# A change to a kernel

A Trainium2 kernel in raw Bass. Each change is traced through the code before it is run; then its result is given, and at the end why.

## The inputs

From the reference program:

~~~python
D_MODEL = 1024
BATCH = 1
SEQ = 256
DEPTH = 2
F32 = jnp.float32
EPS = 1e-6
NEG = -1e30
FORCE = 1e9
D_MIX = D_MODEL
D_LRU = D_MIX // 4
D_ATT = D_MIX // 2
D_CONV = D_MIX - D_LRU - D_ATT
LRU_BLOCKS = 4
LRU_BW = D_LRU // LRU_BLOCKS
LRU_CONV_W = 4
LRU_C = 8.0
HEAD_DIM = 64
N_HEADS = D_ATT // HEAD_DIM
N_KV = 2
GQA = N_HEADS // N_KV
KV_W = N_KV * HEAD_DIM
ROPE_THETA = 10000.0
CMP_LEN = 32
CMP_STRIDE = 16
CMP_HID = 256
SLC_LEN = 64
SLC_TOPN = 16
WINDOW = 512
Q_BLOCK = 128
CONV_K = 31
MOE_GROUPS = 4
MOE_EXPERTS = 4
MOE_TOPK = 2
MOE_HID = 512
IN_SIZES = [D_LRU, D_LRU, D_ATT, KV_W, KV_W, KV_W, KV_W, KV_W, KV_W, 3 * N_HEADS, 2 * D_CONV]
IN_COLS = sum(IN_SIZES)
kernel_name = 'hybrid_rglru_nsa_conformer_hmoe_adaln'
~~~

The reference program's inputs, by name, type and shape:

~~~text
x: float32 [1, 256, 1024]
c: float32 [1, 1024]
positions: int32 [1, 256]
ada_w: float32 [2, 1024, 6144]
ada_b: float32 [2, 6144]
norm1_g: float32 [2, 1024]
norm2_g: float32 [2, 1024]
w_in: float32 [2, 1024, 2328]
lru_conv_w: float32 [2, 4, 256]
lru_conv_b: float32 [2, 256]
lru_wa: float32 [2, 4, 64, 64]
lru_ba: float32 [2, 256]
lru_wx: float32 [2, 4, 64, 64]
lru_bx: float32 [2, 256]
lru_lambda: float32 [2, 256]
cmp_k_w1: float32 [2, 2048, 256]
cmp_k_w2: float32 [2, 256, 64]
cmp_v_w1: float32 [2, 2048, 256]
cmp_v_w2: float32 [2, 256, 64]
cmp_pos_k: float32 [2, 32, 64]
cmp_pos_v: float32 [2, 32, 64]
cnv_dw_w: float32 [2, 31, 256]
cnv_dw_b: float32 [2, 256]
cnv_ln_g: float32 [2, 256]
cnv_ln_b: float32 [2, 256]
out_norm_g: float32 [2, 1024]
w_out: float32 [2, 1024, 1024]
moe_rg_w: float32 [2, 1024, 4]
moe_rg_b: float32 [2, 4]
moe_re_w: float32 [2, 4, 1024, 4]
moe_re_b: float32 [2, 4, 4]
moe_w_gate: float32 [2, 4, 4, 1024, 512]
moe_w_up: float32 [2, 4, 4, 1024, 512]
moe_w_down: float32 [2, 4, 4, 512, 1024]
final_norm_g: float32 [1024]
~~~

## The kernel

This version passes the check below. Parts that the changes do not touch are left out, as marked.

~~~python
import numpy as np
import concourse.bass as bass
from concourse import mybir
from contextlib import ExitStack
P = 128
D = 1024
S = 256
TT = S // P
L = 2
KD = D // P
D_LRU, D_ATT, D_CONV = 256, 512, 256
HD, NH, NKV = 64, 8, 2
# ... lines 13 to 21 left out
CH = 512
# ... lines 23 to 26 left out
NC6 = 6 * D
# ... lines 28 to 38 left out
PARAM, NPARAM = layout([("n1g", KD), ("n2g", KD), ("adab", 4 * KD), ("lcw", 2 * LRU_W), ("lcb", 2), ("ba", 2),
# ... lines 40 to 97 left out
    def loop(self, turn, per):
        self.turn, self.per, self.start = turn, per, dict(self.n)
    def end(self, turns):
        for name, n in self.n.items():
            if n != self.start.get(name, 0):
                assert n - self.start.get(name, 0) == self.per[name], (name, n - self.start.get(name, 0))
                self.n[name] += (turns - 1) * self.per[name]
        self.turn = None
PASS_SEMS = ("act_full", "act_free", "dve_full", "dve_free", "dve_steps", "sel_ready", "ys_ready", "hi_ready",
             "lo_ready", "split_free", "operand_hi", "xg_ready")
TURNS = {"act_full": 2, "act_free": NE + 2, "dve_full": 2 + NE + 1 + 4, "dve_free": 2 + NE + NE + 1 + 4,
         "dve_steps": 6, "sel_ready": 1, "ys_ready": 1, "hi_ready": 4 * 3 * NE, "lo_ready": 4 * 3 * NE,
         "split_free": 4 * 3 * NE, "operand_hi": NE + 1, "xg_ready": 1}
TURNS["act_jobs"], TURNS["dve_jobs"] = TURNS["act_free"], TURNS["dve_free"]
SEMS = ("consts", "c_in", "x_in", "late_in", "sc_ready", "bias_row", "acc_ready", "acc_read", "modcols", "norm_root", "xn_ready",
        "conv_sum", "conv_sq", "conv_sd", "conv_ln", "conv_silu", "conv_sq2", "lru_conv", "lru_at", "lru_q",
        "lru_root", "lru_sq", "rope_ready", "gate_th", "cmp_s", "cmp_p", "s_ready", "p_ready", "pT_read",
        "o_free", "att_ss", "att_root", "att_n", "y_ready", "lg_ready", "lg_exp", "top_d", "top_exp",
        "routed", "lam_a", "lam_e", "lam_w", "lam_ln", "angle", "trig", "x_done", "act_steps", "gain_in",
        "out_ready", "stored", "pool_steps")
# ... lines 118 to 124 stand in the diff
TURN = len(GROUP) // NSLOT
def place(l, name):
    c = BEFORE[l] + (HEADS[l].index(name) if name in HEADS[l] else len(HEADS[l]) + GROUP.index(name))
    return c % NSLOT, c // NSLOT
def build(nc, d, out):
    f32, i32, f32r = mybir.dt.float32, mybir.dt.int32, mybir.dt.float32r
    ALU, ACT, X = mybir.AluOpType, mybir.ActivationFunctionType, mybir.AxisListType.X
    ctx = ExitStack()
    with ctx:
        def sb(name, shape, dt=f32):
            return ctx.enter_context(nc.sbuf_tensor(name, shape, dt))
        def sems(names, prefix=""):
            return {n: ctx.enter_context(nc.semaphore(prefix + n)) for n in names}
        ring = [sb(f"ring{i}", [P, SLOT]) for i in range(NSLOT)]
        const = sb("const", [P, NCONST])
        param = [sb(f"param{l}", [P, NPARAM]) for l in range(L)]
        x = sb("x", [P, TT, D])
        xn = sb("xn", [P, TT, D])
        hT = sb("hT", [P, KD, S])
        yT = sb("yT", [P, KD, S])
        acc = sb("acc", [P, 3, D])
        grow = sb("grow", [P, D])
# ... lines 147 to 166 left out
        wh = [sb(f"wh{i}", [P, QT], f32r) for i in range(NQ)]
        wl = [sb(f"wl{i}", [P, QT], f32r) for i in range(NQ)]
        xgh, xgl = (sb(name, [P, KD, P], f32r) for name in ("xgh", "xgl"))
        hidTh, hidTl = ([sb(f"{name}{i}", [P, FH], f32r) for i in range(2)] for name in ("hidTh", "hidTl"))
        cacc = sb("cacc", [P, 2, S])
        lamb = sb("lamb", [P, L, 6])
        ltmp = sb("ltmp", [P, L, 12])
        mx = sb("mx", [P, NH, 4])
        sums = sb("sums", [P, TT, 3, NH])
        coef = sb("coef", [P, TT, 3, NH])
        cmx = sb("cmx", [P, NH])
        we = sb("we", [P, TT, NE])
        rt = sb("rt", [P, 256])
        flag = sb("flag", [1, 2], i32)
        sel = sb("sel", [P, TT, P])
        selT = sb("selT", [P, TT, P])
        wslot = sb("wslot", [P, NE])
        gcur = sb("gcur", [P, 8])
        arena = sb("arena", [P, 3072])
        silu = [arena[:, 0:512], arena[:, 512:1024]]
# ... lines 187 to 193 stand in the diff
        otmp = hT[:, 6:8, :].rearrange("p a b -> p (a b)")
        scmp = hT[:, 4, 0:NH * NCMP]
        pcT = hT[:, 5, 0:P]
        xc, thr, thi, av = (xn[:, i // 2, 512 * (i % 2):512 * (i % 2) + 512].rearrange("p (a b) -> p a b", a=2)
                            for i in range(4))
        tv = yT[:, 2:4, :]
        cu, cth, csq = (arena[:, 512 * i:512 * (i + 1)].rearrange("p (a b) -> p a b", a=2) for i in range(3))
        crs, crs2 = arena[:, 1536:1792], arena[:, 1792:2048]
        vcT = arena[:, 2048:2304]
        glg = arena[:, 2304:2816].rearrange("p (a b) -> p a b", a=2)
        lrs = arena[:, 2816:3072]
        ropa, ropb = arena[:, 0:512], arena[:, 512:1024]
        blkG = arena[:, 0:2 * LP * NKV * NCMP].rearrange("p (v k h n) -> p v k h n", v=2, k=LP, h=NKV)
        bank = [ctx.enter_context(nc.psum_tensor(f"bank{i}", [P, 512], f32)) for i in range(8)]
        opsum = bank[6:8]
        q = sems(SEMS + PASS_SEMS)
        second = [sems(PASS_SEMS, f"second{l}_") for l in range(L)]
        loaded = [ctx.enter_context(nc.semaphore(f"loaded{i}")) for i in range(NSLOT)]
        loaded2 = [[ctx.enter_context(nc.semaphore(f"second{l}_loaded{i}")) for i in range(3)] for l in range(L)]
        def C(name, rows=P):
# ... lines 214 to 237 left out
        def _(pe):
            n = Waits()
            mm = nc.tensor.matmul
            def proj_ch(b, l, name, c0, tiles, at=0):
                w = k3(slot_of(l, name)[:, :], KD) if name != "win" else \
                    k3(slot_of(l, name)[:, 0:KD * (C_WIN[1] - C_WIN[0])], KD)
                for i in range(tiles):
                    for k in range(KD):
                        last = mm(b[:, at + i * S:at + (i + 1) * S], w[:, k, c0 + i * P:c0 + (i + 1) * P],
                                  hT[:, k, :], start=(k == 0), stop=(k == KD - 1))
                return last
            def proj_tok(b, l, name, c0, width):
                w = k3(slot_of(l, name)[:, :], KD) if name != "win" else \
                    k3(slot_of(l, name)[:, 0:KD * (C_WIN[1] - C_WIN[0])], KD)
                for t in range(TT):
                    for k in range(KD):
                        last = mm(b[:, t * width:(t + 1) * width], hT[:, k, t * P:(t + 1) * P],
                                  w[:, k, c0:c0 + width], start=(k == 0), stop=(k == KD - 1))
                return last
            def arrived(l, name):
                s, before = place(l, name)
                pe.wait_ge(loaded[s], 16 * (before + 1))
            def job(which, key, m, n, signalled):
                full, free = which + "_full", which + "_free"
                pe.wait_ge(m[free], n(free))
                if signalled:
                    n(full)
                    written[key] = full, n.n[full]
                k = n.n[free]
                drained[key] = free, k + 3
                bank_of[key] = abank(k) if which == "act" else dbank(k)
                return bank_of[key]
            def act_job(*key, m=q, n=n, signalled=True):
                return job("act", key, m, n, signalled)
            def dve_job(*key, m=q, n=n, signalled=True):
                return job("dve", key, m, n, signalled)
            def wait_drained(*key, m=q, n=n):
# ... lines 275 to 286 stand in the diff
                    last = mm(b[:, :], ones, acc[:, (6 * l + part) % 3, h * CH:(h + 1) * CH], start=True, stop=False)
                    if h:
                        last.then_inc(q["acc_read"], 1)
                    last = mm(b[:, :], C("ones", 1), brow[part][:, h * CH:(h + 1) * CH], start=False, stop=True)
                    last.then_inc(q["act_full"], 1)
            def rows_to_hT(l, norm):
                pe.wait_ge(q["xn_ready"], n("xn_ready"))
                for j in range(KD // 2):
                    b = act_job("hT", l, norm, j) if j % 2 == 0 else dve_job("hT", l, norm, j)
                    for i in range(2):
                        for t in range(TT):
                            last = nc.tensor.transpose(b[:, i * S + t * P:i * S + (t + 1) * P],
                                                       xn[:, t, 2 * j + i:D:KD], ident)
                    last.then_inc(q["act_full" if j % 2 == 0 else "dve_full"], 1)
                wait_drained("hT", l, norm, 2)
                wait_drained("hT", l, norm, 3)
            def sum_rows(b, src, last_sem):
                for ct in range(2):
                    last = mm(b[:, 0:S], ones, src[:, ct, :], start=(ct == 0), stop=(ct == 1))
# ... lines 306 to 355 left out
            def gather(m, n, l, kind):
                pe.wait_ge(m["sel_ready"], n("sel_ready"))
                for ks in GATHER:
                    ring_of, name = (dve_job, "dve_full") if ks is GATHER[-1] else (act_job, "act_full")
                    b = ring_of(kind, l, "gather", ks[0], m=m, n=n)
                    for i, k in enumerate(ks):
                        for t in range(TT):
                            last = mm(b[:, i * P:(i + 1) * P], xn[:, t, k:D:KD], sel[:, t, :],
                                      start=(t == 0), stop=(t == TT - 1))
                    last.then_inc(m[name], 1)
            def moe_pass(m, n, l, kind):
# ... lines 367 to 379 left out
                def quarter(products):
                    i = n.n.get("hi_ready", 0) % NQ
                    pe.wait_ge(m["hi_ready"], n("hi_ready"))
                    for w, part in ((wh[i], 0), (wh[i], 1), (wl[i], 0)):
                        if w is wl[i]:
                            pe.wait_ge(m["lo_ready"], n("lo_ready"))
                        for dst, left, c, start, stop in products:
                            last = mm(dst, left[part], w[:, c:c + CH], start=start and w is wh[i] and part == 0,
# ... lines 388 to 390 left out
                def up(c, e):
                    b = (adrain if c == "g" else vdrain)(c, e, signalled=False)
                    for i in range(4):
                        quarter([(b[:, :], (xgh[:, k, :], xgl[:, k, :]), (k % 2) * CH, k == 0, k == KD - 1)
# ... lines 395 to 402 left out
                def down(e):
                    wait_drained(kind, l, "hidT", e, m=m, n=n)
                    for j in range(FH // P):
                        left = tuple(part[e % 2][:, j * P:(j + 1) * P] for part in (hidTh, hidTl))
                        quarter([(opsum[h][:, :], left, h * CH, e == 0 and j == 0, e == NE - 1 and j == FH // P - 1)
# ... lines 408 to 430 left out
                for t in range(TT):
                    for h in range(2):
                        b = vdrain("scatter", t, h)
                        mm(b[:, :], selT[:, t, :], ys[:, h * CH:(h + 1) * CH], start=True, stop=True)\
                            .then_inc(m["dve_full"], 1)
            pe.wait_ge(q["consts"], 32)
            mod_cols(0, 0)
            mod_cols(0, 1)
            for l in range(L):
                rows_to_hT(l, 0)
# ... lines 441 to 462 left out
                    w = W(l, name).rearrange("p (a b) -> p a b", a=2)
                    for ct in range(2):
                        last = mm(b[:, ct * S:(ct + 1) * S], w[:, ct, :], xc[:, ct, :], start=True, stop=True)
                    last.then_inc(q["act_full"], 1)
                b = dve_job("conv_mean", l)
                pe.wait_ge(q["conv_sum"], n("conv_sum"))
                sum_rows(b, cacc, "dve_full")
                arrived(l, "win")
                proj_ch(act_job("kw", l), l, "win", 0, 1).then_inc(q["act_full"], 1)
                proj_tok(act_job("vwin", l), l, "win", P, P + 3 * NH).then_inc(q["act_full"], 1)
                used["head", l, "win"] = written["vwin", l]
                wait_drained("kw", l)
                for lo, hi in ((0, 2), (2, 4), (4, 6), (6, 7)):
                    b = dve_job("rope", l, lo)
                    mm(b[:, 0:(hi - lo) * S], C("rot"), raw[:, lo:hi, :], start=True, stop=True)\
                        .then_inc(q["dve_full"], 1)
                b = act_job("conv_sd", l)
                pe.wait_ge(q["conv_sq"], n("conv_sq"))
                sum_rows(b, csq, "act_full")
# ... lines 482 to 487 stand in the diff
                    b = act_job("kcat", l, h)
                    mm(b[:, :], dup[:, h, :], raw[:, 5:7, :], start=True, stop=True).then_inc(q["act_full"], 1)
                for h in range(NKV):
# ... lines 491 to 496 stand in the diff
                wait_drained("blk", l, 1)
                for kv, name in enumerate(("cmpk", "cmpv")):
                    b = act_job(name, l)
                    arrived(l, name)
                    w = k3(slot_of(l, name)[:, :], LP)
                    for m_ in range(2):
                        for k in range(LP):
                            last = mm(b[:, m_ * 32:m_ * 32 + NKV * NCMP], w[:, k, m_ * P:(m_ + 1) * P],
                                      blkG[:, kv, k, :, :].rearrange("p a b -> p (a b)"),
                                      start=(k == 0), stop=(k == LP - 1))
                    last.then_inc(q["act_full"], 1)
                    used["head", l, name] = written[name, l]
                wait_drained("cmpv", l)
                b = act_job("kcmp", l)
                w2 = W(l, "w2k").rearrange("p (a b) -> p a b", a=2)
                for m_ in range(2):
                    last = mm(b[:, 0:NKV * NCMP], w2[:, m_, :], hidc[:, 0, m_, :], start=(m_ == 0), stop=(m_ == 1))
                last.then_inc(q["act_full"], 1)
                b = dve_job("vcmp", l)
                w2 = W(l, "w2v").rearrange("p (a b) -> p a b", a=2)
                for h in range(NKV):
                    for m_ in range(2):
                        last = mm(b[0:NCMP, h * HD:(h + 1) * HD], hidc[:, 1, m_, h * NCMP:(h + 1) * NCMP],
                                  w2[:, m_, :], start=(m_ == 0), stop=(m_ == 1))
                last.then_inc(q["dve_full"], 1)
                b = dve_job("vblk", l)
                wait_drained("vcmp", l)
                rep = C("rep", NCMP).rearrange("p (a b) -> p a b", a=2)
# ... lines 525 to 544 stand in the diff
                    name = "out" + str(h)
                    arrived(l, name)
                    w = k3(slot_of(l, name)[:, :], KD)
                    for t in range(TT):
                        b = dve_job("out", l, h, t)
                        for k in range(KD):
                            last = mm(b[:, :], yT[:, k, t * P:(t + 1) * P], w[:, k, :],
# ... lines 552 to 562 stand in the diff
                    for k in range(KD):
                        last = mm(b[:, t * NR:(t + 1) * NR], hT[:, k, t * P:(t + 1) * P], w[:, k, :],
                                  start=(k == 0), stop=(k == KD - 1))
                last.then_inc(q["dve_full"], 1)
                b = dve_job("ranks", l)
                pe.wait_ge(q["lg_ready"], n("lg_ready"))
                oh = rt[:, 0:TT * NG].rearrange("p (t g) -> p t g", t=TT)
                mm(b[:, 0:NG], C("tri"), oh[:, 0, :], start=True, stop=True)
                mm(b[:, NG:2 * NG], ones, oh[:, 0, :], start=True, stop=False)
                mm(b[:, NG:2 * NG], C("tri"), oh[:, 1, :], start=False, stop=True)
                mm(b[:, 2 * NG:3 * NG], ones, oh[:, 0, :], start=True, stop=False)
                mm(b[:, 2 * NG:3 * NG], ones, oh[:, 1, :], start=False, stop=True).then_inc(q["dve_full"], 1)
                gather(q, n, l, "first")
                with pe.Fori(0, NG) as g:
                    n.loop(g, TURNS)
                    moe_pass(q, n, l, "loop")
                    n.end(NG)
                n("xg_ready")
                pe.wait_ge(q["routed"], l + 1)
                full = pe.value_load(flag[0:1, 0:1], min_val=0, max_val=1)
# ... lines 583 to 587 left out
        def _(act):
# ... lines 589 to 599 left out
            def evac(dst, src_cols=512, rows=P):
                b = full()
                return A(dst, b[0:rows, 0:src_cols], ACT.Copy).then_inc(q["act_free"], 1)
            def row_roots():
                for t in range(TT):
                    last = A(arena[:, t * D:(t + 1) * D], x[:, t, :], ACT.Square, accum_out=stat[:, t:t + 1])
                step(last)
                own()
                A(stat[:, 2:4], stat[:, 0:2], ACT.Sqrt, bias=C("eps"), scale=1.0 / D).then_inc(q["norm_root"], 1)
            def rows_to_hT(norm):
                act.wait_ge(q["modcols"], n("modcols"))
                for j in (0, 2):
                    b = full()
                    for i in range(2):
                        k = 2 * j + i
                        last = A(hT[:, k, :], b[:, i * S:(i + 1) * S], ACT.Identity,
                                 bias=cols[:, 2 * norm, k:k + 1], scale=amul[:, norm, k:k + 1])
                    last.then_inc(q["act_free"], 1)
# ... lines 618 to 677 left out
            for l in range(L):
# ... lines 679 to 681 left out
                rows_to_hT(0)
                if l == 0:
                    act.wait_ge(q["angle"], n("angle"))
                    A(sinT[:, :], arena[:, 0:S], ACT.Sin)
                    A(cosT[:, :], arena[:, S:2 * S], ACT.Sin).then_inc(q["trig"], 1)
# ... lines 687 to 690 left out
                evac(cu)
                b = full()
                A(cth, b[:, :], ACT.Tanh, scale=0.5).then_inc(q["act_free"], 1)
                evac(xlp[:, :, LRU_W - 1:])
                b = full()
                A(glg, b[:, :], ACT.Gelu_apprx_tanh).then_inc(q["act_free"], 1)
                evac(raw[:, 0:2, :])
                evac(raw[:, 2:4, :])
                evac(raw[:, 4:6, :])
                evac(vcT, S)
                evac(vslc[:, :, :], TT * P)
                for i, dst in enumerate((thr, thi)):
                    b = full()
                    for ct in range(2):
                        last = A(dst[:, ct, :], b[:, ct * S:(ct + 1) * S], ACT.Tanh,
                                 bias=lamb[:, l, 2 + 2 * i + ct:3 + 2 * i + ct], scale=0.5)
                    last.then_inc(q["act_free"], 1)
                own_drain()
                for ct in range(2):
                    A(av[:, ct, :], thr[:, ct, :], ACT.Exp, bias=lamb[:, l, ct:ct + 1], scale=lamb[:, l, ct:ct + 1])
                for ct in range(2):
                    last = A(tv[:, ct, :], thr[:, ct, :], ACT.Tanh, bias=lamb[:, l, ct:ct + 1],
                             scale=lamb[:, l, ct:ct + 1])
# ... lines 714 to 719 stand in the diff
                act.wait_ge(q["lru_q"], n("lru_q"))
                A(thr, thr, ACT.Sqrt, scale=-1.0).then_inc(q["lru_root"], 1)
                b = full()
# ... lines 723 to 728 stand in the diff
                for ct in range(2):
                    last = A(cacc[:, ct, :], cacc[:, ct, :], ACT.Silu, bias=W(l, "lnb")[:, ct:ct + 1],
                             scale=W(l, "lng")[:, ct:ct + 1])
# ... lines 732 to 746 stand in the diff
                    A(scmp, scmp, ACT.Exp, scale=HD ** -0.5).then_inc(q["cmp_p"], 1)
                    for i in range(NH + 2):
                        if i < NH:
                            act.wait_ge(q["s_ready"], n("s_ready"))
                            for ty in range(2):
                                seg = sp[i % 3][:, ty * S:ty * S + w]
                                last = A(seg, seg, ACT.Exp, bias=mx[:, i, 2 + ty:3 + ty],
                                         accum_out=sums[:, t, 1 + ty, i:i + 1])
                            last.then_inc(q["p_ready"], 1)
                        if i == 1:
                            evac(pcT[0:NH * NCMP, :], P, NH * NCMP)
                        if i >= 2 and i % 2 == 0:
                            h = (l * TT + t) * NH + i - 2
                            if h >= 3:
                                act.wait_ge(q["pT_read"], h - 2)
                            evac(pT[(i - 2) % 3][:, 0:2 * w], 2 * w)
                for t in range(TT):
                    act.wait_ge(q["att_ss"], n("att_ss"))
                    A(astat[:, t, 1:2], astat[:, t, 0:1], ACT.Sqrt, bias=C("eps"), scale=1.0 / D_ATT)\
                        .then_inc(q["att_root"], 1)
                act.dma_start(brow[5], d["ada_b"][l:l + 1, 5 * D:6 * D]).then_inc(q["bias_row"], 16)
                act.wait_ge(q["x_done"], n("x_done"))
                row_roots()
                rows_to_hT(1)
                evac(grow[:, 0:CH])
                evac(grow[:, CH:D])
# ... lines 773 to 795 left out
            act.wait_ge(*sem_at(q, written["cols", L - 1, 4]))
# ... lines 797 to 800 left out
        def _(vec):
# ... lines 802 to 809 left out
            def do(ins, name="dve_steps"):
                step(ins, name)
                own(name)
# ... lines 813 to 823 left out
            def modulation(part):
                for h in range(2):
                    name = "ada" + str(2 * part + h)
# ... lines 827 to 829 left out
                    dst = acc[:, part, h * CH:(h + 1) * CH]
                    do(ts(dst, w[:, 0, :], sc[:, 0:1], None, ALU.mult))
                    for k in range(1, KD):
                        sig = "acc_ready" if h and k == KD - 1 else "dve_steps"
                        do(V.scalar_tensor_tensor(dst, w[:, k, :], sc[:, k:k + 1], dst, ALU.mult, ALU.add), sig)
                    used["head", 0, name] = (sig, made.n[sig])
            def mod_cols(l, col):
                b = full()
                do(V.tensor_tensor(cols[:, col, :], b[:, 0:KD], W(l, "adab")[:, col * KD:(col + 1) * KD], ALU.add), "dve_free")
            def gain_cols(l, norm, name):
                do(V.scalar_tensor_tensor(amul[:, norm, :], cols[:, 2 * norm + 1, :], 1.0, W(l, name),
                                          ALU.add, ALU.mult), "modcols")
            def normalize_rows():
                wait("norm_root")
                do(V.reciprocal(stat[:, 4:6], stat[:, 2:4]))
                for t in range(TT):
                    do(ts(xn[:, t, :], x[:, t, :], stat[:, 4 + t:5 + t], None, ALU.mult),
                       "xn_ready" if t == TT - 1 else "dve_steps")
            def rows_to_hT(norm):
                for j in (1, 3):
                    b = full()
                    for i in range(2):
                        k = 2 * j + i
                        step(ts(hT[:, k, :], b[:, i * S:(i + 1) * S], amul[:, norm, k:k + 1],
                                cols[:, 2 * norm, k:k + 1], ALU.mult, ALU.add), "dve_free" if i else "dve_steps")
# ... lines 855 to 908 left out
            def select_tokens():
                do(ts(gcur[:, 1:3], gsel, gcur[:, 0:1], None, ALU.is_equal))
                do(V.tensor_tensor(gcur[:, 3:5], gcur[:, 1:3], own1, ALU.mult))
                for t in range(TT):
                    do(ts(sel[:, t, :], C("iota"), gcur[:, 3 + t:4 + t], None, ALU.is_equal),
                       "sel_ready" if t == TT - 1 else "dve_steps")
# ... lines 915 to 922 left out
                def do(ins, name="dve_steps"):
                    step(ins, name)
                    vec.wait_ge(m[name], made.now(name))
# ... lines 926 to 935 left out
            def moe_pass(m, n, made, l, kind):
# ... lines 937 to 972 left out
                if kind == "loop":
                    do(ts(gcur[:, 0:1], gcur[:, 0:1], 1.0, None, ALU.add))
                    do(ts(gcur[:, 1:3], gsel, gcur[:, 0:1], None, ALU.is_equal))
                    do(V.tensor_tensor(gcur[:, 3:5], gcur[:, 1:3], own1, ALU.mult))
                    for t in range(TT):
                        step(ts(sel[:, t, :], C("iota"), gcur[:, 3 + t:4 + t], None, ALU.is_equal),
# ... lines 979 to 994 left out
                for h in range(2):
                    step(V.tensor_tensor(ys[:, h * CH:(h + 1) * CH], opsum[h][:, :],
                                         grow[:, h * CH:(h + 1) * CH], ALU.mult), "ys_ready" if h else "dve_steps")
                for t in range(TT):
                    for h in range(2):
                        b = full()
                        dst = x[:, t, h * CH:(h + 1) * CH]
# ... lines 1002 to 1005 left out
            def tables():
                vec.wait_ge(q["late_in"], 16 * L)
# ... lines 1008 to 1012 left out
                ang, rnd, r2 = arena[:, 0:S], arena[:, 2 * S:3 * S], arena[:, S:2 * S]
# ... lines 1014 to 1017 left out
                for part in (C1, C2, C3):
                    do(V.scalar_tensor_tensor(ang, rnd, -part, ang, ALU.mult, ALU.add))
# ... lines 1020 to 1024 left out
                for l in range(L):
                    do(V.scalar_tensor_tensor(ltmp[:, l, 0:2], W(l, "lam"), -1.0, W(l, "lam"), ALU.mult, ALU.max), "lam_a" if l == L - 1 else "dve_steps")
# ... lines 1027 to 1037 left out
                for l in range(L):
# ... lines 1039 to 1051 left out
            mod_cols(0, 0)
            mod_cols(0, 1)
            gain_cols(0, 0, "n1g")
            for l in range(L):
                if l:
                    normalize_rows()
                rows_to_hT(0)
# ... lines 1059 to 1115 left out
                wait_drained("conv_sd", l)
                do(V.reciprocal(crs, crs))
                do(V.tensor_tensor(cacc[:, :, :], cacc[:, :, :], crs.unsqueeze(1).to_broadcast([P, 2, S]),
                                   ALU.mult), "conv_ln")
                gn = W(l, "gn")
                wait_drained("lru_rms", l)
                do(V.reciprocal(lrs, lrs))
                for ct in range(2):
                    do(V.scalar_tensor_tensor(yT[:, ct, :], xc[:, ct, :], gn[:, ct:ct + 1], lrs,
                                              ALU.mult, ALU.mult), "y_ready" if ct else "dve_steps")
                for h in range(NKV):
                    b = full()
                    for kv in range(2):
                        src = b[:, kv * S:(kv + 1) * S].rearrange("p (m s r) -> p m s r", s=CMP_STRIDE // 2, r=2)
                        pos = W(l, "posk" if kv == 0 else "posv")
                        for r in range(2):
                            lo, hi = r * HD, (r + 1) * HD
                            for a in range(2):
                                step(V.tensor_tensor(
                                    blkG[lo:hi, kv, 8 * a:8 * a + 8, h, :],
# ... lines 1136 to 1141 stand in the diff
                do(ts(gates[:, :, :, :], gates[:, :, :, :], 0.5, 0.5, ALU.mult, ALU.add))
                wait_drained("conv_rms", l)
                do(V.reciprocal(crs2, crs2))
                for ct in range(2):
                    do(V.scalar_tensor_tensor(yT[:, 6 + ct, :], cacc[:, ct, :], gn[:, 6 + ct:7 + ct], crs2,
                                              ALU.mult, ALU.mult), "y_ready" if ct else "dve_steps")
                b = full()
                do(V.tensor_copy(vcmp[:, :, :], b[0:NCMP, 0:NKV * HD].rearrange("p (a b) -> p a b", a=NKV)),
                   "dve_free")
                b = full()
# ... lines 1152 to 1160 stand in the diff
                    do(ts(oatt[t], oatt[t], astat[:, t, 2:3], None, ALU.mult), "att_n")
                for t in range(TT):
# ... lines 1163 to 1170 stand in the diff
                        b = full()
# ... lines 1172 to 1177 stand in the diff
                    return rt[:, lo:lo + TT * NG].rearrange("p (t g) -> p t g", t=TT)
                def tv2(lo):
                    return rt[:, lo:lo + TT]
                def bc(ap):
                    return ap.unsqueeze(2).to_broadcast([P, TT, NG])
                def row4(name):
                    return C(name).unsqueeze(1).to_broadcast([P, TT, NG])
                def first_max(scores, top, onehot, scratch, index):
                    do(V.tensor_reduce(top, scores, X, ALU.max))
                    do(V.tensor_tensor(scratch, scores, bc(top), ALU.is_ge))
# ... lines 1188 to 1196 stand in the diff
                                   W(l, "rb").unsqueeze(1).to_broadcast([P, TT, NR]), ALU.add), "dve_free")
                first_max(lg[:, :, 0:NG], tv2(48), tg(0), tg(50), gsel)
                do(V.tensor_tensor(tg(50), lg[:, :, 0:NG], bc(tv2(48)), ALU.subtract))
                do(V.tensor_copy(tg(180), tg(0)), "lg_ready")
                prod = rt[:, 80:112].rearrange("p (t g e) -> p t g e", t=TT, g=NG)
                for t in range(TT):
                    do(V.tensor_tensor(prod[:, t, :, :], lg[:, t, NG:].rearrange("p (g e) -> p g e", g=NG),
                                       tg(0)[:, t, :].unsqueeze(2).to_broadcast([P, NG, NE]), ALU.mult))
                    do(V.tensor_reduce(tg(72)[:, t, :], prod[:, t, :, :].rearrange("p g e -> p e g"), X, ALU.add))
                first_max(tg(72), tv2(112), tg(114), tg(188), tv2(196))
                do(V.scalar_tensor_tensor(tg(122), tg(114), NEG, tg(72), ALU.mult, ALU.add))
                first_max(tg(122), tv2(130), tg(132), tg(188), tv2(196))
                do(V.tensor_tensor(tv2(140), tv2(130), tv2(112), ALU.subtract), "top_d")
                b = full()
# ... lines 1211 to 1216 stand in the diff
                do(V.tensor_reduce(rt[:, 169:170], rt[:, 160:164], X, ALU.add))
                do(V.tensor_copy(flag[:, :], rt[0:1, 168:170]), "routed")
                wait("lg_exp")
                do(V.tensor_reduce(tv2(68), tg(60), X, ALU.add))
                do(V.reciprocal(tv2(170), tv2(68)))
                wait("top_exp")
                do(ts(tv2(144), tv2(142), 1.0, None, ALU.add))
                do(V.reciprocal(tv2(146), tv2(144)))
                do(V.tensor_tensor(tv2(148), tv2(142), tv2(146), ALU.mult))
                do(V.tensor_tensor(tg(114), tg(114), bc(tv2(146)), ALU.mult))
# ... lines 1227 to 1234 stand in the diff
                gather(q, n, made, l, "first")
                with vec.Fori(0, NG) as g:
                    n.loop(g, TURNS)
                    made.loop(g, TURNS)
                    moe_pass(q, n, made, l, "loop")
                    n.end(NG)
                    made.end(NG)
                more = vec.value_load(flag[0:1, 0:1], min_val=0, max_val=1)
                with vec.If(more > 0):
                    m2, made2 = second[l], Waits()
                    credits(m2)
                    made2("dve_free", 3)
                    def do2(ins, name="dve_steps"):
                        ins.then_inc(m2[name], 1)
                        vec.wait_ge(m2[name], made2(name))
                    do2(V.tensor_copy(gcur[:, 0:1], rt[:, 169:170]))
                    do2(ts(own1, own1, -float(P), None, ALU.add))
                    do2(ts(gcur[:, 1:3], gsel, gcur[:, 0:1], None, ALU.is_equal))
                    do2(V.tensor_tensor(gcur[:, 3:5], gcur[:, 1:3], own1, ALU.mult))
                    for t in range(TT):
                        do2(ts(sel[:, t, :], C("iota"), gcur[:, 3 + t:4 + t], None, ALU.is_equal),
# ... lines 1256 to 1259 left out
                do(V.memset(gcur[:, 0:1], 0.0), "x_done")
# ... lines 1261 to 1263 left out
            for t in range(TT):
                do(V.scalar_tensor_tensor(xn[:, t, :], x[:, t, :], stat[:, 4 + t:5 + t], acc[:, 1, :],
                                          ALU.mult, ALU.mult), "out_ready")
        @block.gpsimd
        def _(pool):
            made = Waits()
            made("acc_ready", 2)
            def do(ins, name="pool_steps"):
                ins.then_inc(q[name], 1)
                pool.wait_ge(q[name], made(name))
            def modulation(l, part, names, last_use):
                pool.wait_ge(*last_use)
                for h, (ring_l, name) in enumerate(names):
# ... lines 1277 to 1280 left out
                    do(add(w, w, sc[:, :].unsqueeze(2).to_broadcast([P, KD, CH]), ALU.mult))
                    do(add(w[:, 0:4, :], w[:, 0:4, :], w[:, 4:8, :], ALU.add))
                    do(add(w[:, 0:2, :], w[:, 0:2, :], w[:, 2:4, :], ALU.add))
                    sig = "acc_ready" if h else "pool_steps"
                    do(add(acc[:, (6 * l + part) % 3, h * CH:(h + 1) * CH], w[:, 0, :], w[:, 1, :], ALU.add), sig)
                    used["head", ring_l, name] = (sig, made.n[sig])
            pool.wait_ge(q["sc_ready"], 1)
            for l in range(L):
                for part in range(2, 6):
                    last_use = {2: ("acc_read", 2 * l), 3: written["cols", l, 0], 4: written["cols", l, 1],
                                5: ("acc_read", 2 * l + 1)}[part]
                    if part == 2 and l == 0:
                        last_use = ("sc_ready", 1)
                    modulation(l, part, [(l, "ada" + str(2 * part + h)) for h in range(2)], sem_at(q, last_use))
                if l < L - 1:
                    for part in range(2):
                        modulation(l + 1, part, [(l, "next" + str(2 * part + h)) for h in range(2)],
                                   sem_at(q, written["cols", l, 3 + part]))
        @block.sync
        def _(sync):
            def source(l, name):
# ... lines 1302 to 1304 left out
                if kind == "ada":
                    c = CH * int(name[3:])
                    return d["ada_w"][l].rearrange("(p k) n -> p k n", k=KD)[:, :, c:c + CH]
# ... lines 1308 to 1310 left out
                if kind == "out":
                    c = CH * int(name[3:])
                    return d["w_out"][l].rearrange("(k p) n -> p k n", p=P)[:, :, c:c + CH]
# ... lines 1314 to 1332 left out
            for l in range(1, L):
                sync.dma_start(param[l][:, :], d["params"][l]).then_inc(q["late_in"], 16)
            first, rest = GROUP[:NSLOT], GROUP[NSLOT:]
            for l in range(L):
# ... lines 1337 to 1370 left out
            for t in range(TT):
                sync.wait_ge(q["out_ready"], t + 1)
                sync.dma_start(out[0, t * P:(t + 1) * P, :], xn[:, t, :]).then_inc(q["stored"], 16)
            sync.wait_ge(q["stored"], 16 * TT)
INS = ("moe_w_gate", "moe_w_up", "moe_w_down", "ada_w", "ada_b", "w_in", "w_out", "cmp_k_w1", "cmp_v_w1", "x")
def kernel(**inputs):
# ... lines 1377 to 1384 left out
    params = np.zeros((L, P, NPARAM), np.float32)
    for l in range(L):
# ... lines 1387 to 1390 left out
        put("n2g", dcol(a["norm2_g"][l]))
        put("adab", np.concatenate([dcol(a["ada_b"][l, i * D:(i + 1) * D]) for i in (0, 1, 3, 4)], 1))
# ... lines 1393 to 1412 left out
        rw = np.concatenate([a["moe_rg_w"][l], a["moe_re_w"][l].transpose(1, 0, 2).reshape(D, NG * NE)], 1)
# ... lines 1414 to 1422 left out
    arrays["final_norm_g"] = np.ascontiguousarray(np.broadcast_to(a["final_norm_g"], (P, D)))
# ... lines 1424 to 1429 left out
    out = nc.dram_tensor("out", (1, S, D), mybir.dt.float32, kind="ExternalOutput").ap()
# ... lines 1431 to 1433 left out
~~~

## The check

Each version is built for the chip and then run in the instruction-level simulator with its race detector on. The run must end, and the outputs must be finite and agree with the reference within bounds. A version can fail by a data race, a semaphore race, a deadlock, NaN or inf, wrong values, a read of memory that it has not written, or a refusal by the build. The simulator fills memory that was never written with NaN and refuses most reads of bytes that still belong to an earlier tile.

## Change 1, to the kernel above

~~~diff
--- before.py
+++ after.py
@@ -118,7 +118,7 @@
 OWN = ("conv", "ada4", "lru", "ada5", "q", "kv", "win", "ada6", "ada7", "cmpk", "cmpv", "ada8", "ada9", "ada10",
        "ada11")
 HEADS = [(("ada0", "ada1", "ada2", "ada3") if l == 0 else ()) + OWN +
-         (("next0", "next1", "out0", "out1", "next2", "next3") if l < L - 1 else ("out0", "out1")) for l in range(L)]
+         (("next0", "next1", "next2", "next3", "out0", "out1") if l < L - 1 else ("out0", "out1")) for l in range(L)]
 GATHER = ((0, 1, 2), (3, 4, 5), (6, 7))
 GROUP = ("g0", "u0", "g1", "u1", "d0", "g2", "u2", "d1", "g3", "u3", "d2", "d3")
 BEFORE = [sum(len(HEADS[i]) + NG * len(GROUP) for i in range(l)) for l in range(L)]
@@ -187,7 +187,7 @@
         hid = [arena[:, 1024:1536], arena[:, 1536:2048]]
         xg = arena[:, 2048:3072].rearrange("p (k c) -> p k c", c=P)
         ys = raw[:, 0:4, :].rearrange("p a b -> p (a b)")
-        brow = {2: xn[0:1, 1, :], 5: arena[0:1, 2 * D:3 * D]}
+        brow = {2: hT[0:1, 0:4, :].rearrange("p a b -> p (a b)"), 5: arena[0:1, 2 * D:3 * D]}
         sp = [arena[:, 512 * i:512 * (i + 1)] for i in range(3)]
         pT = [arena[:, 1536 + 512 * i:2048 + 512 * i] for i in range(3)]
         oatt = [hT[:, 2 * t:2 * t + 2, :].rearrange("p a b -> p (a b)") for t in range(TT)]
@@ -275,12 +275,12 @@
                 pe.wait_ge(*sem_at(m, drained[key], n.turn))
             def mod_cols(l, part):
                 b = dve_job("cols", l, part)
-                pe.wait_ge(q["acc_ready"], n("acc_ready"))
+                pe.wait_ge(q["acc_ready"], 6 * l + part + 1)
                 for k in range(KD):
                     last = mm(b[:, k:k + 1], acc[:, (6 * l + part) % 3, k:D:KD], ones[:, 0:1], start=True, stop=True)
                 last.then_inc(q["dve_full"], 1)
             def mod_row(part, l):
-                pe.wait_ge(q["acc_ready"], n("acc_ready"))
+                pe.wait_ge(q["acc_ready"], 6 * l + part + 1)
                 pe.wait_ge(q["bias_row"], n("bias_row", 16))
                 for h in range(2):
                     b = act_job("row", l, part, h)
@@ -482,6 +482,7 @@
                 b = act_job("lru_rms", l)
                 pe.wait_ge(q["lru_sq"], n("lru_sq"))
                 sum_rows(b, thr, "act_full")
+                mod_row(2, l)
                 pe.wait_ge(q["rope_ready"], n("rope_ready"))
                 dup = C("dup").rearrange("p (a b) -> p a b", a=2)
                 for h in range(NKV):
@@ -491,6 +492,7 @@
                     b = dve_job("blk", l, h)
                     mm(b[:, 0:S], dup[:, h, :], raw[:, 4, :], start=True, stop=True)
                     mm(b[:, S:2 * S], dup[:, h, :], vcT, start=True, stop=True).then_inc(q["dve_full"], 1)
+                mod_cols(l, 3)
                 b = act_job("conv_rms", l)
                 pe.wait_ge(q["conv_sq2"], n("conv_sq2"))
                 sum_rows(b, csq, "act_full")
@@ -525,20 +527,18 @@
                 for h in range(NKV):
                     last = mm(b[0:NH * NCMP, 0:HD], rep[:, h, :], vcmp[:, h, :], start=(h == 0), stop=(h == NKV - 1))
                 last.then_inc(q["dve_full"], 1)
-                mod_row(2, l)
-                mod_cols(l, 3)
                 wait_drained("kcmp", l)
                 wait_drained("kcat", l, 1)
                 wait_drained("vblk", l)
                 for t in range(TT):
                     attention(l, t)
+                mod_cols(l, 4)
                 for t in range(TT):
                     b = dve_job("attT", l, t)
                     pe.wait_ge(q["att_n"], n("att_n"))
                     for j in range(D_ATT // P):
                         last = nc.tensor.transpose(b[:, j * P:(j + 1) * P], oatt[t][:, j * P:(j + 1) * P], ident)
                     last.then_inc(q["dve_full"], 1)
-                mod_cols(l, 4)
                 pe.wait_ge(q["y_ready"], n("y_ready", 2))
                 wait_drained("attT", l, 1)
                 for h in range(2):
@@ -552,11 +552,11 @@
                                       start=(k == 0), stop=(k == KD - 1))
                         last.then_inc(q["dve_full"], 1)
                     used["head", l, name] = written["out", l, h, TT - 1]
-                rows_to_hT(l, 1)
-                mod_row(5, l)
                 if l < L - 1:
                     mod_cols(l + 1, 0)
                     mod_cols(l + 1, 1)
+                rows_to_hT(l, 1)
+                mod_row(5, l)
                 b = dve_job("logits", l)
                 w = W(l, "rw").rearrange("p (k n) -> p k n", k=KD)
                 for t in range(TT):
@@ -714,6 +714,7 @@
                 last.then_inc(q["lru_at"], 1)
                 evac(raw[:, 6, :], S)
                 evac(vwin[:, :, :], TT * (P + 3 * NH))
+                act.dma_start(brow[2], d["ada_b"][l:l + 1, 2 * D:3 * D]).then_inc(q["bias_row"], 16)
                 own_drain()
                 A(gates[:, :, :, :].rearrange("p t h j -> p t (h j)"), vwin[:, :, P:], ACT.Tanh, scale=0.5)\
                     .then_inc(q["gate_th"], 1)
@@ -723,6 +724,8 @@
                 A(crs, b[:, 0:S], ACT.Sqrt, bias=C("eps"), scale=1.0 / D_CONV).then_inc(q["act_free"], 1)
                 b = full()
                 A(lrs, b[:, 0:S], ACT.Sqrt, bias=C("eps"), scale=1.0 / D_LRU).then_inc(q["act_free"], 1)
+                evac(grow[:, 0:CH])
+                evac(grow[:, CH:D])
                 evac(kcat[:, 0, :, :])
                 evac(kcat[:, 1, :, :])
                 act.wait_ge(q["conv_ln"], n("conv_ln"))
@@ -732,15 +735,11 @@
                 last.then_inc(q["conv_silu"], 1)
                 b = full()
                 A(crs2, b[:, 0:S], ACT.Sqrt, bias=C("eps"), scale=1.0 / D_CONV).then_inc(q["act_free"], 1)
-                act.wait_ge(q["y_ready"], 2 * l + 1)
-                act.dma_start(brow[2], d["ada_b"][l:l + 1, 2 * D:3 * D]).then_inc(q["bias_row"], 16)
                 for kv in range(2):
                     b = full()
                     A(hidc[:, kv, :, :], b[:, 0:64].rearrange("p (a b) -> p a b", a=2)[:, :, 0:NKV * NCMP],
                       ACT.Gelu_apprx_tanh).then_inc(q["act_free"], 1)
                 evac(kcmp[:, :], NKV * NCMP)
-                evac(grow[:, 0:CH])
-                evac(grow[:, CH:D])
                 for t in range(TT):
                     w = (t + 1) * P
                     act.wait_ge(q["cmp_s"], n("cmp_s"))
@@ -1136,6 +1135,7 @@
                                     src[lo:hi, a:a + NCMP, :, r].rearrange("p n s -> p s n"),
                                     pos[lo:hi, 8 * a:8 * a + 8].unsqueeze(2).to_broadcast([HD, 8, NCMP]), ALU.add),
                                      "dve_free" if kv and r and a else "dve_steps")
+                mod_cols(l, 2)
                 wait("conv_silu")
                 do(V.tensor_tensor(csq, cacc[:, :, :], cacc[:, :, :], ALU.mult), "conv_sq2")
                 wait("gate_th")
@@ -1152,9 +1152,10 @@
                 R = NH * NCMP
                 do(V.tensor_tensor(vblk[:, :, :], b[0:R, 0:HD].unsqueeze(1).to_broadcast([R, NH, HD]),
                                    C("blk", R).unsqueeze(2).to_broadcast([R, NH, HD]), ALU.mult), "dve_free")
-                mod_cols(l, 2)
                 for t in range(TT):
                     attention(l, t)
+                mod_cols(l, 3)
+                gain_cols(l, 1, "n2g")
                 for t in range(TT):
                     wait("att_root")
                     do(V.reciprocal(astat[:, t, 2:3], astat[:, t, 1:2]))
@@ -1163,8 +1164,6 @@
                     b = full()
                     do(V.tensor_tensor(yT[:, 2:6, t * P:(t + 1) * P], b[:, :].rearrange("p (a b) -> p a b", a=4),
                                        gn[:, 2:6].unsqueeze(2).to_broadcast([P, 4, P]), ALU.mult), "dve_free")
-                mod_cols(l, 3)
-                gain_cols(l, 1, "n2g")
                 wait_drained("row", l, 2, 1)
                 for h in range(2):
                     for t in range(TT):
@@ -1172,6 +1171,9 @@
                         dst = x[:, t, h * CH:(h + 1) * CH]
                         do(V.tensor_tensor(ropa, b[:, :], grow[:, h * CH:(h + 1) * CH], ALU.mult), "dve_free")
                         do(V.tensor_tensor(dst, dst, ropa, ALU.add), "x_done" if h and t else "dve_steps")
+                if l < L - 1:
+                    mod_cols(l + 1, 0)
+                    mod_cols(l + 1, 1)
                 normalize_rows()
                 rows_to_hT(1)
                 def tg(lo):
@@ -1188,9 +1190,6 @@
                     do(V.scalar_tensor_tensor(scratch, scratch, -1000.0, row4("gfar"), ALU.mult, ALU.add))
                     do(V.tensor_reduce(index, scratch, X, ALU.min))
                     do(V.tensor_tensor(onehot, row4("gidx"), bc(index), ALU.is_equal))
-                if l < L - 1:
-                    mod_cols(l + 1, 0)
-                    mod_cols(l + 1, 1)
                 lg = rt[:, 8:8 + TT * NR].rearrange("p (t n) -> p t n", t=TT)
                 b = full()
                 do(V.tensor_tensor(lg, b[:, 0:TT * NR].rearrange("p (t n) -> p t n", t=TT),
@@ -1211,6 +1210,8 @@
                 do(V.tensor_tensor(tg(150), b[:, 0:2 * NG].rearrange("p (t g) -> p t g", t=TT), tg(0), ALU.mult))
                 do(V.tensor_reduce(own1, tg(150), X, ALU.add))
                 do(ts(own1, own1, 1.0, None, ALU.add))
+                do(V.memset(gcur[:, 0:1], 0.0))
+                select_tokens()
                 do(ts(rt[:, 164:168], b[:, 2 * NG:3 * NG], float(P), None, ALU.is_gt), "dve_free")
                 do(V.tensor_reduce(rt[:, 168:169], rt[:, 164:168], X, ALU.max))
                 do(V.tensor_tensor(rt[:, 160:164], rt[:, 164:168], C("gidx"), ALU.mult))
@@ -1227,8 +1228,6 @@
                 do(V.tensor_tensor(tg(132), tg(132), bc(tv2(148)), ALU.mult))
                 do(V.tensor_tensor(tg(114), tg(114), tg(132), ALU.add))
                 do(V.tensor_tensor(we[:, :, :], tg(114), bc(tv2(170)), ALU.mult))
-                do(V.memset(gcur[:, 0:1], 0.0))
-                select_tokens()
                 wait_drained("row", l, 5, 1)
                 if l < L - 1:
                     gain_cols(l + 1, 0, "n1g")
~~~

### Trace

1. The hunks in order.
- `HEADS`: next2 and next3 move ahead of out0 and out1.
- `brow[2]`: from `xn[0:1, 1, :]` to `hT[0:1, 0:4, :]`, 4*256 = 1024 floats.
- PE `mod_cols`/`mod_row`: wait for acc_ready at 6l+part+1.
- PE: row 2 moves after lru_rms, cols 3 after blk, cols 4 after attention, the next cols before `rows_to_hT(l, 1)`.
- ACT: the bias DMA goes after the vwin evacuation without its y_ready wait; the grow evacuations go after lrs.
- DVE: the matching `mod_cols` and `gain_cols` moves.
- DVE: the gcur memset and `select_tokens()` move up into the rank block.

2. Do acc_ready values match? DVE makes 1 and 2. Pool starts at 2 and produces parts 2, 3, 4, 5, next 0, next 1: 3, 4, 5, 6, 7, 8. Layer 0 waits are row 2 at 3, cols 3 at 4, cols 4 at 5, next cols at 7 and 8, row 5 at 6. Layer 1 starts with row 2 at 9, and Pool makes that 9. The last wait is row 5 at 12. Each value is exact, and row 5 after 8 is merely already met.

3. Are acc slots reused too early? Part 5 uses slot 2 and waits acc_read 2l+1, raised by row 2's last acc reader. Next 0 takes slot 0 after `written["cols", l, 3]`; next 1 takes slot 1 after cols 4. Layer 1 part 2 uses slot 2 and waits acc_read 2, raised by row 5. TensorE matmuls complete in program order, as the Trainium skill's TensorE page states, so each increment covers earlier reads.

4. Can the ring deadlock? out0 and out1 now follow four next tiles. Pool consumes next2/next3 once cols 4 is written, and PE issues cols 4 before attT and the out products. The next cols on PE need only Pool work whose waits (cols 3, cols 4, acc_read) lie behind PE. cols 3 before cmpk needs ada6/ada7, which precede cmpk in `OWN`. No printed cycle exists; the sync loop is left out.

5. DVE job order on PE: blk 0, blk 1, cols 3, vcmp, vblk, attention, cols 4, attT, out, next 0, next 1, hT, logits. DVE consumes blk, `mod_cols(l, 2)`, vcmp, vblk, attention, `mod_cols(l, 3)`, attT, out, next 0, next 1, hT, logits. These agree. ACT: conv_sd, lru_rms, row h0, row h1, kcat 0, kcat 1, conv_rms match crs, lrs, grow, grow, kcat, kcat, crs2. Job totals at the Fori are unchanged, so the bank phase stays put.

6. Does the bias DMA overwrite live hT? The last printed reader is `proj_tok(act_job("vwin", l), ...)`; the vwin evacuation's `full()` precedes the DMA on ACT. PE waits bias_row before reading: 16, then 32 after row 5. DVE's oatt lies in hT 0:4, but attention follows vblk's dve_full, issued after row 2. Closed by PE order.

7. What did the removed `y_ready, 2 * l + 1` protect? It protected xn, no longer the target. For hidc, `wait_drained("blk", l, 1)` precedes cmpk, and DVE evacuates blk after the LRU y_ready step, so the order survives.

8. Are cols or grow changed under readers? The next cols write columns 0 and 1, while `rows_to_hT(1)` reads column 2 and amul 1. modcols increments keep their order. grow's previous readers were DVE's MoE products, ahead of x_done and the next layer's normalisation.

9. Is select_tokens ready earlier? own1 gets its +1 first; gsel comes from the first `first_max`; gcur is zeroed just before. Its writes go to gcur and sel, not the rt scratch. The rank bank stays held until the later dve_free step.

10. Who reads `we`? It is written after the new sel_ready, so a PE read ordered only by sel_ready would race. The printed gather reads only xn and sel, and row 5 has finished with arena 2048 before xg is filled. DVE's own gather follows `we`, so anything waiting for the last xg chunk is covered. The PE reader of `we` and its wait are left out of moe_pass; no printed line shows an uncovered read.

11. Weighing: orders, counts, slots and the new brow region close on printed lines. The riskiest new access in print is the bias DMA into hT, closed by the vwin `full()`. The early sel_ready against `we` remains the main doubt, possibly a race, but it is not shown. The forecast is a pass.

Verdict before the run: it passes the check (chance of passing: 63 in 100).

### Result

The version passed the check.

## Why change 1 passed

A near version failed with a data race:

~~~text
RaceCondition: Single-core race (core 0)
READ(acc) without proper synchronization with prior op WRITE(acc) which is Pool instruction #49, but this READ is only synchronized with Pool instructions through #45.
Prior Instruction I-7428 :  PL TensorTensor wait:S[pool_steps]>=38 out=[dt.float32@acc_set+1024:[[3072, 128], [1, 512]]] in=[dt.float32@ring1_set:[[4096, 128], [1, 512]], dt.float32@ring1_set+512:[[4096, 128], [1, 512]]] op=AluOpType.add  update:S[pool_steps]++1
[cut]
~~~

From that version to this one:

~~~diff
--- before.py
+++ after.py
@@ -276,10 +276,10 @@
             def mod_cols(l, part):
                 b = dve_job("cols", l, part)
-                pe.wait_ge(q["acc_ready"], n("acc_ready"))
+                pe.wait_ge(q["acc_ready"], 6 * l + part + 1)
                 for k in range(KD):
                     last = mm(b[:, k:k + 1], acc[:, (6 * l + part) % 3, k:D:KD], ones[:, 0:1], start=True, stop=True)
                 last.then_inc(q["dve_full"], 1)
             def mod_row(part, l):
-                pe.wait_ge(q["acc_ready"], n("acc_ready"))
+                pe.wait_ge(q["acc_ready"], 6 * l + part + 1)
                 pe.wait_ge(q["bias_row"], n("bias_row", 16))
                 for h in range(2):
~~~

It holds because the change reorders PE's readers of `acc`, and each now waits for its own part with `pe.wait_ge(q["acc_ready"], 6 * l + part + 1)`. The rule comes from the code: `acc_ready` rises once per part in Pool's order 2, 3, 4, 5, next 0, next 1 (3 to 8 in layer 0). PE now reads next 0 and next 1 before row 5.

The near version used `n("acc_ready")`, which numbers waits in PE's order. There next 0 waited for 6 and next 1 for 7, each one too low.

The message fits next 1. Each part makes 7 `pool_steps`, so five parts plus three steps give `pool_steps`>=38. `acc_set+1024` is slot (6+1)%3 = 1, first half. Value 7 covers only next 0, which fits "only synchronized with Pool instructions through #45". The PE read is likely `mod_cols(l + 1, 1)`.

Next 0 was probably covered through the ring: with four slots, `out1` (tile 24) refills the slot of `next1` (tile 20), which Pool releases at 7. `NSLOT` and the sync loop are not printed.

Before the change, row 5 waited at 6 ahead of the next columns at 7 and 8, so the running count matched.

The trace in hindsight. The forecast was right. Step 2 decided it: recounting gives waits 3, 4, 5, 7, 8, 6 in layer 0 and 9 for row 2 of layer 1, each equal to Pool's value for that part. Step 3's slots also recount correctly. One detail of step 6 is wrong: `bias_row` at 32 is row 5's own wait, made before it reads, and row 2 of layer 1 waits for 48. Its conclusion about `hT` does not rest on that number. The last step names the bias DMA as the riskiest access, while the near failure lay in the count that step 2 had closed. Step 4 rested partly on the unprinted sync loop, step 7 on the unprinted place of `hidc`, and step 10 on the unprinted reader of `we`. The result settles the doubts about a ring deadlock and about `we` for the simulator only; the chip was not run.

To carry over. When consumers of a counted semaphore are reordered but the producer is not, recompute for each consumer the value at which its own item is complete. A running count of waits is right only while both orders agree.
